# Transformer trunk with stick-breaking attention, differential attention, dense FFN, routed experts

A Trainium2 kernel in Tile, and a series of changes to it. Each change is traced through the code, then its result is given.

The kernel keeps the 256 by 1024 hidden state in `h` and runs four parts: stick-breaking attention, a dense feed-forward layer, differential attention and eight routed experts, with a second expert pass under `tc.If(n_most > 128)`. `Stream` loads weights on the sync queue into `raws`; ScalarE and VectorE split each into `w_hi` and `w_lo`, and `mm3` forms each product with these weights from three matmuls. `Clockwork` interleaves the side work: each `work.tick()` in a projection runs the queued calls whose step has come, sorted by step and then by queue number, so code order decides what is issued before what. PSUM is divided into four `mm` tiles, two `z` tiles and one each of `o0` and `o1`, and `xt` gives two slots each to `x_hi` and `x_lo`. Semaphores follow from the order in which the code writes and reads each tile.

## The inputs

The reference program's inputs, by name, type and shape:

~~~text
x: float32 [1, 256, 1024]
sb_norm_g: float32 [1, 1024]
sb_w_qkv: float32 [1, 1024, 3072]
sb_w_o: float32 [1, 1024, 1024]
kv_norm_g: float32 [1024]
diff_w_kv: float32 [1024, 2048]
diff_norm_g: float32 [1, 1024]
diff_w_q: float32 [1, 1024, 1024]
diff_lambda_q1: float32 [1, 64]
diff_lambda_k1: float32 [1, 64]
diff_lambda_q2: float32 [1, 64]
diff_lambda_k2: float32 [1, 64]
diff_subln_g: float32 [1, 128]
diff_w_o: float32 [1, 1024, 1024]
ffn_norm_g: float32 [2, 1024]
dense_w_gate_up: float32 [1, 1024, 5632]
dense_w_down: float32 [1, 2816, 1024]
moe_w_router: float32 [1, 1024, 8]
moe_w_gate_up: float32 [1, 8, 1024, 7168]
moe_w_down: float32 [1, 8, 3584, 1024]
final_norm_g: float32 [1024]
~~~

## The kernel

This version passes the check below.

~~~python
import math
from contextlib import ExitStack
import numpy as np
import concourse.bass as bass
import concourse.tile as tile
from concourse import mybir
from concourse._compat import with_exitstack
F32 = mybir.dt.float32
F32R = mybir.dt.float32r
I32 = mybir.dt.int32
AF = mybir.ActivationFunctionType
ALU = mybir.AluOpType
AX = mybir.AxisListType
PSUM = bass.MemoryType.PSUM
D = 1024
S = 256
FF = 2816
NE = 8
FE = 3584
EPS = 1e-5
LAMBDA_INIT = 0.8 - 0.6 * math.exp(-0.3)
BIG = 2.0 ** 100
RAW_BUFS = 9
SPLIT_BUFS = 4
_WIDTHS = [("ident", 128), ("mask_a", 128), ("mask_b", 128), ("neg_tri", 128), ("neg_one", 128), ("one", 128),
           ("before", 128), ("slots", 256), ("cos", 32), ("sin", 32), ("less", 64)]
_COLS, _at = {}, 0
for _n, _w in _WIDTHS:
    _COLS[_n] = (_at, _w)
    _at += _w
N_CONST = _at
def make_consts():
    c = np.zeros((128, N_CONST), np.float32)
    def put(name, a):
        lo, w = _COLS[name]
        c[:, lo:lo + w] = np.broadcast_to(a, (128, w))
    i = np.arange(128)
    put("ident", np.eye(128))
    put("mask_a", np.where(i[:, None] < i[None, :], 0.0, -BIG))
    put("mask_b", np.where(i[None, :] <= i[:, None], 0.0, -BIG))
    put("neg_tri", np.where(i[:, None] >= i[None, :], -1.0, 0.0))
    put("neg_one", -1.0)
    put("one", 1.0)
    put("before", i[:, None] < i[None, :])
    put("slots", np.arange(256)[None, :])
    inv = np.float32(500000.0) ** (-np.arange(0, 16, 2, dtype=np.float32) / np.float32(16))
    ang = np.arange(S, dtype=np.float32)[:, None] * inv[None, :].astype(np.float32)
    cos, sin = np.cos(ang), np.sin(ang)
    put("cos", np.concatenate([cos, cos], 1).reshape(2, 128, 16).transpose(1, 0, 2).reshape(128, 32))
    put("sin", np.concatenate([-sin, sin], 1).reshape(2, 128, 16).transpose(1, 0, 2).reshape(128, 32))
    e = np.arange(NE)
    put("less", (e[None, :] < e[:, None]).reshape(1, 64))
    return c
class Clockwork:
    def __init__(self):
        self.now, self.n, self.due = 0, 0, []
    def later(self, steps, fn, *a):
        self.at(self.now + steps, fn, *a)
    def at(self, step, fn, *a):
        self.due.append((step, self.n, fn, a))
        self.n += 1
    def tick(self):
        self.now += 1
        ready = sorted(x[:2] + (k,) for k, x in enumerate(self.due) if x[0] <= self.now)
        for _, n, _ in ready:
            k = next(k for k, x in enumerate(self.due) if x[1] == n)
            _, _, fn, a = self.due.pop(k)
            fn(*a)
    def flush(self):
        while self.due:
            self.tick()
class Stream:
    def __init__(self, nc, raws, parts, items):
        self.nc, self.raws, self.parts, self.items = nc, raws, parts, items
        self.raw, self.split = {}, {}
        self.loaded = self.done = self.used = 0
    def start(self, n=RAW_BUFS):
        while self.loaded < min(n, len(self.items)):
            self._load()
    def _load(self):
        if self.loaded < len(self.items):
            ap = self.items[self.loaded][0]
            t = self.raws.tile([128, ap.shape[1], ap.shape[2]], F32, name="raw")
            self.nc.sync.dma_start(t, ap)
            self.raw[self.loaded] = t
            self.loaded += 1
    def _split(self):
        i, half = divmod(self.done, 2)
        t, by_column = self.raw[i], self.items[i][1]
        a, b = t.shape[1], t.shape[2]
        if by_column:
            b //= 2
            src = t[:, :, half * b:(half + 1) * b]
        else:
            a //= 2
            src = t[:, half * a:(half + 1) * a]
        hi = self.parts.tile([128, a, b], F32R, name="w_hi")
        lo = self.parts.tile([128, a, b], F32R, name="w_lo")
        self.nc.scalar.copy(hi, src)
        self.nc.vector.tensor_tensor(lo, src, hi.bitcast(F32), op=ALU.subtract)
        self.split[self.done] = (hi, lo)
        self.done += 1
        if half:
            del self.raw[i]
            self._load()
    def next(self, ahead=SPLIT_BUFS - 1):
        while self.done < min(self.used + 1 + ahead, 2 * len(self.items)):
            self._split()
        self.used += 1
        return self.split.pop(self.used - 1)
@with_exitstack
def trunk(ctx: ExitStack, tc: tile.TileContext, a, cst, out, dbg=None):
    nc = tc.nc
    dbg = dbg or {}
    ctx.enter_context(tc.manual_schedule())
    consts = ctx.enter_context(tc.tile_pool(name="consts", bufs=1))
    raws = ctx.enter_context(tc.tile_pool(name="raws", bufs=RAW_BUFS))
    parts = ctx.enter_context(tc.tile_pool(name="parts", bufs=SPLIT_BUFS))
    work = Clockwork()
    def up(w, col, width=512):
        v = w[:, col:col + width].rearrange("(c p) f -> p c f", p=128)
        n = 2048 // width
        return [(v[:, k:k + n], False) for k in range(0, 8, n)]
    def down(w, row, rows, by_column):
        v = w[row:row + rows].rearrange("(c p) f -> p c f", p=128)
        if by_column and rows == 512:
            return [(v[:, :, n * 512:(n + 1) * 512], False) for n in range(2)]
        return [(v[:, k:k + 2], by_column) for k in range(0, rows // 128, 2)]
    wqkv, wo_a = a["sb_w_qkv"][0], a["sb_w_o"][0]
    wkv, wq, wo_b = a["diff_w_kv"], a["diff_w_q"][0], a["diff_w_o"][0]
    wgu, wd = a["dense_w_gate_up"][0], a["dense_w_down"][0]
    egu, ed = a["moe_w_gate_up"][0], a["moe_w_down"][0]
    f_chunks = [(f, min(512, FF - f)) for f in range(0, FF, 512)]
    def o_loads(w):
        v = w.rearrange("(c p) f -> p c f", p=128)
        return [(v[:, 4 * k:4 * k + 4, n * 512:(n + 1) * 512], False) for k in range(2) for n in range(2)]
    items = []
    for part, g in ((0, 0), (1, 0), (0, 1), (1, 1), (2, 0), (2, 1)):
        items += up(wqkv, part * D + g * 512)
    items += o_loads(wo_a)
    for k in range(len(f_chunks) + 1):
        if k < len(f_chunks):
            f, n = f_chunks[k]
            items += up(wgu, f, n) + up(wgu, FF + f, n)
        if k:
            items += down(wd, *f_chunks[k - 1], True)
    for g in range(2):
        items += up(wq, g * 512) + up(wkv, g * 512)
    for g in range(2):
        items += up(wkv, D + g * 512)
    items += o_loads(wo_b)
    def moe_items():
        r = []
        order = [(e, f) for e in range(NE) for f in range(0, FE, 512)]
        for k in range(len(order) + 1):
            if k < len(order):
                e, f = order[k]
                r += up(egu[e], f) + up(egu[e], FE + f)
            if k:
                e, f = order[k - 1]
                r += down(ed[e], f, 512, False)
        return r
    items += moe_items()
    h = consts.tile([128, 2, D], F32)
    C = consts.tile([128, N_CONST], F32)
    grow = consts.tile([64, 128], F32)
    grow0 = consts.tile([32, 128], F32)
    ident_r = consts.tile([128, 128], F32R)
    mask_ra = consts.tile([128, 256], F32R)
    mask_rb = consts.tile([128, 256], F32R)
    gcol = consts.tile([128, 64], F32)
    half_neg = consts.tile([128, 16], F32)
    lam_in = consts.tile([128, 4, 64], F32)
    wr = consts.tile([128, 8, NE], F32)
    pos = consts.tile([128, 2, NE], F32)
    rg = consts.tile([128, 2, NE, 2], F32)
    most_i = consts.tile([128, 1], I32)
    def const(name):
        lo, w = _COLS[name]
        return C[:, lo:lo + w]
    ident = const("ident")
    nc.vector.memset(grow, 0.0)
    nc.vector.memset(grow0, 0.0)
    nc.vector.memset(half_neg, -0.5)
    x_in = a["x"][0].rearrange("(t p) d -> p t d", p=128)
    W = Stream(nc, raws, parts, items)
    gains = [a["sb_norm_g"][0], a["ffn_norm_g"][0], a["kv_norm_g"], a["diff_norm_g"][0]]
    nc.scalar.dma_start(grow0[0:8], gains[0].rearrange("(c p) -> c p", p=128))
    nc.sync.dma_start(h[:, :, :512], x_in[:, :, :512])
    nc.scalar.dma_start(ident, cst[:, :128])
    W.start(1)
    nc.sync.dma_start(h[:, :, 512:], x_in[:, :, 512:])
    W.start(2)
    for k in range(1, 4):
        nc.scalar.dma_start(grow[8 * k:8 * k + 8], gains[k].rearrange("(c p) -> c p", p=128))
    nc.scalar.dma_start(grow[32:33], a["diff_subln_g"])
    W.start(3)
    nc.sync.dma_start(C[:, 128:], cst[:, 128:])
    W.start()
    nc.scalar.preload_act_table_set("natural_log_exp_and_others")
    for k, n in enumerate(["q1", "k1", "q2", "k2"]):
        nc.gpsimd.dma_start(lam_in[:, k], a[f"diff_lambda_{n}"].to_broadcast([128, 64]))
    nc.gpsimd.dma_start(wr, a["moe_w_router"][0].rearrange("(c p) e -> p c e", p=128))
    def late_consts():
        p = zt()
        nc.tensor.transpose(p[:, :64], grow, ident[:64, :64])
        nc.vector.tensor_copy(gcol[:, 8:], p[:, 8:64])
        nc.scalar.copy(ident_r, ident)
        for k in range(2):
            nc.scalar.copy(mask_ra[:, k * 128:(k + 1) * 128], const("mask_a"))
            nc.scalar.copy(mask_rb[:, k * 128:(k + 1) * 128], const("mask_b"))
    rms = ctx.enter_context(tc.tile_pool(name="rms", bufs=2))
    def rsqrt(dst, ss, n, width):
        m = rms.tile([128, 16], F32, name="ms")
        nc.vector.tensor_scalar(m[:, :n], ss, 1.0 / width, EPS, op0=ALU.mult, op1=ALU.add)
        nc.gpsimd.tensor_tensor(dst, m[:, :n], half_neg[:, :n], op=ALU.pow)
    def row_scale(r, rq=None):
        ss = rms.tile([128, 2, 2], F32, name="ss")
        for n in range(2):
            squares(ss, n)
        finish_scale(ss, r, rq)
    def squares(ss, n):
        for t in range(2):
            sq = rms.tile([128, 512], F32, name="sq", bufs=1)
            nc.scalar.activation(sq, h[:, t, n * 512:(n + 1) * 512], AF.Square, accum_out=ss[:, n, t:t + 1])
    def finish_scale(ss, r, rq=None):
        nc.vector.tensor_tensor(ss[:, 0], ss[:, 0], ss[:, 1], op=ALU.add)
        rsqrt(r, ss[:, 0], 2, D)
        if rq is not None:
            nc.vector.tensor_scalar(rq, r, 0.125, None, op0=ALU.mult)
    def new_r():
        return rms.tile([128, 2], F32, name="r"), rms.tile([128, 2], F32, name="rq")
    mm = ctx.enter_context(tc.tile_pool(name="mm", bufs=4, space=PSUM))
    zp = ctx.enter_context(tc.tile_pool(name="z", bufs=2, space=PSUM))
    op = ctx.enter_context(tc.tile_pool(name="o", bufs=1, space=PSUM))
    def zt():
        return zp.tile([128, 512], F32, name="z")
    def mt():
        return mm.tile([128, 512], F32, name="mm")
    def mm3(p, xh, xl, wh, wl, start, stop):
        nc.tensor.matmul(p, xh, wh, start=start, stop=False)
        nc.tensor.matmul(p, xh, wl, start=False, stop=False)
        nc.tensor.matmul(p, xl, wh, start=False, stop=stop)
    def split_t(ps, src, dsts, c0, scale):
        p = ps()
        pv = p.rearrange("p (c n) -> p c n", c=2)
        for c in range(2):
            for t in range(2):
                nc.tensor.transpose(pv[:, c, t * 128:(t + 1) * 128], src(t, c), ident)
        for hi, lo, g in dsts:
            if g is None:
                nc.scalar.copy(hi[:, c0:c0 + 2], pv)
                nc.vector.tensor_tensor(lo[:, c0:c0 + 2], pv, hi[:, c0:c0 + 2].bitcast(F32), op=ALU.subtract)
                continue
            for c in range(2):
                col = gcol[:, g + scale * c:g + scale * c + 1]
                nc.scalar.activation(hi[:, c0 + c], pv[:, c], AF.Copy, scale=col)
                nc.vector.scalar_tensor_tensor(lo[:, c0 + c], pv[:, c], col, hi[:, c0 + c].bitcast(F32),
                                               op0=ALU.mult, op1=ALU.subtract)
    def to_t(nat, dst, t):
        p = mt().rearrange("p (c n) -> p c n", c=4)
        for c in range(4):
            nc.tensor.transpose(p[:, c], nat[:, t, c * 128:(c + 1) * 128], ident)
        if t:
            nc.vector.tensor_copy(dst[:, :, t * 128:(t + 1) * 128], p)
        else:
            nc.scalar.copy(dst[:, :, t * 128:(t + 1) * 128], p)
    def project(mm, xh, xl, width=512, nsub=4):
        ps = [mm.tile([128, 512], F32, name="mm") for _ in range(2)]
        a_n = 8 // nsub
        for s in range(nsub):
            wh, wl = W.next()
            for t in range(2):
                for k in range(a_n):
                    c = a_n * s + k
                    mm3(ps[t][:, :width], xh[:, c, t * 128:(t + 1) * 128], xl[:, c, t * 128:(t + 1) * 128],
                        wh[:, k], wl[:, k], c == 0, c == 7)
                work.tick()
        return ps
    def transpose_h(ps, dsts, half):
        for q in range(2):
            transpose_q(ps, dsts, 2 * half + q)
    def transpose_q(ps, dsts, q):
        c0 = 2 * q
        split_t(ps, lambda t, c: h[:, t, (c0 + c) * 128:(c0 + c + 1) * 128],
                [(hi, lo, g + c0) for hi, lo, g in dsts], c0, 1)
    def transpose_later(dsts, half):
        for q in range(2):
            work.later(2 + q, transpose_q, zt, dsts, 2 * half + q)
    def out_project(mm, oh, ol, before_last, between):
        ps = {(n, t): mm.tile([128, 512], F32, name="mm") for n in range(2) for t in range(2)}
        for k in range(2):
            if k:
                before_last()
            for n in range(2):
                for s in range(2):
                    wh, wl = W.next()
                    for t in range(2):
                        for j in range(2):
                            c = 4 * k + 2 * s + j
                            mm3(ps[n, t], oh[:, c, t * 128:(t + 1) * 128], ol[:, c, t * 128:(t + 1) * 128],
                                wh[:, j], wl[:, j], c == 0, c == 7)
                        work.tick()
                if k:
                    for t in range(2):
                        hs = h[:, t, n * 512:(n + 1) * 512]
                        nc.vector.tensor_tensor(hs, ps[n, t], hs, op=ALU.add)
                    between(n)
    xtp = ctx.enter_context(tc.tile_pool(name="xt", bufs=2))
    def new_xt():
        return (xtp.tile([128, 8, S], F32R, name="x_hi"), xtp.tile([128, 8, S], F32R, name="x_lo"))
    with ExitStack() as st:
        qk = st.enter_context(tc.tile_pool(name="qk_a", bufs=2))
        sc = st.enter_context(tc.tile_pool(name="sc_a", bufs=2))
        p = zt()
        nc.tensor.transpose(p[:, :32], grow0, ident[:32, :32])
        nc.vector.tensor_copy(gcol[:, :8], p[:, :8])
        xh, xl = new_xt()
        transpose_h(zt, [(xh, xl, 0)], 0)
        for q in range(2):
            work.later(1 + q, transpose_q, zt, [(xh, xl, 0)], 2 + q)
        r, rq = new_r()
        work.later(4, row_scale, r, rq)
        work.later(6, late_consts)
        oh, ol = new_xt()
        def to_heads(ps, scale, eng, dst):
            nat = qk.tile([128, 2, 512], F32, name="nat", bufs=1)
            for t in range(2):
                if eng == "act":
                    nc.scalar.activation(nat[:, t], ps[t], AF.Copy, scale=scale[:, t:t + 1])
                else:
                    nc.vector.tensor_scalar(nat[:, t], ps[t], scale[:, t:t + 1], None, op0=ALU.mult)
            for t in range(2):
                work.later(2 + t, to_t, nat, dst, t)
        def sb_heads(g, qT, kT, v, first, pace, from_values):
            ws, zs, sps = {}, {}, {}
            ob = {}
            def scores(i):
                pr, r0 = i // 2, 64 * (i % 2)
                z = zs[i] = zt()
                q_, k_ = qT[r0:r0 + 64, pr], kT[r0:r0 + 64, pr]
                nc.tensor.matmul(z.rearrange("p (a b) -> p a b", b=256)[:, :, :128], k_[:, :128],
                                 q_.rearrange("p (a b) -> p a b", b=128), start=True, stop=False,
                                 skip_group_check=True)
                nc.tensor.matmul(z[:, 128:256], k_[:, 128:], q_[:, 128:], start=False, stop=False,
                                 skip_group_check=True)
                nc.tensor.matmul(z[:, :256], ident_r, mask_ra, start=False, stop=False, skip_group_check=True)
                e = sc.tile([128, 384], F32, name="e")
                nc.scalar.activation(e, z[:, :384], AF.Abs)
                nc.scalar.activation(e, e, AF.Exp, scale=-1.0)
                nc.scalar.activation(e, e, AF.Ln, bias=1.0)
                sp = sps[i] = sc.tile([128, 384], F32, name="sp")
                nc.vector.scalar_tensor_tensor(sp, z[:, :384], 0.0, e, op0=ALU.max, op1=ALU.add)
            def weights(i):
                z, sp = zs.pop(i), sps.pop(i)
                nc.tensor.matmul(z[:, :384], const("neg_tri"), sp, start=False, stop=False, skip_group_check=True)
                nc.tensor.matmul(z[:, 256:384], const("neg_one"), sp[:, 128:256], start=False, stop=True,
                                 skip_group_check=True)
                w = ws[i] = qk.tile([128, 384], F32, name="w", bufs=11)
                nc.scalar.activation(w, z[:, :384], AF.Exp)
            def values(i):
                w = ws.pop(i)
                if i == 0:
                    ob[0] = op.tile([128, 512], F32, name="o0")
                    ob[1] = op.tile([128, 512], F32, name="o1")
                c = slice(i * 64, (i + 1) * 64)
                nc.tensor.matmul(ob[0][:, c], w[:, :128], v[:, 0, c], start=i == 0, stop=i == 7,
                                 skip_group_check=True)
                nc.tensor.matmul(ob[1][:, c], w[:, 256:384], v[:, 0, c], start=i == 0, stop=False,
                                 skip_group_check=True)
                nc.tensor.matmul(ob[1][:, c], w[:, 128:256], v[:, 1, c], start=False, stop=i == 7,
                                 skip_group_check=True)
            def finish():
                nat = qk.tile([128, 2, 512], F32, name="nat", bufs=1)
                nc.scalar.copy(nat[:, 0], ob[0])
                nc.vector.tensor_copy(nat[:, 1], ob[1])
                def turn(q):
                    split_t(zt if g else mt, lambda t, c: nat[:, t, (2 * q + c) * 128:(2 * q + c + 1) * 128],
                            [(oh, ol, None)], 4 * g + 2 * q, 0)
                for q in range(2):
                    work.later(1 + q, turn, q)
            for i in range(8):
                k = int(pace * i)
                work.at(first + k, scores, i)
                work.at(first + k + 2, weights, i)
                last = max(first + k + 5, from_values + i // 2)
                work.at(last, values, i)
            work.at(last + 1, finish)
        base = work.now
        vs = [qk.tile([128, 2, 512], F32, name="v") for _ in range(2)]
        for g in range(2):
            qT = qk.tile([128, 4, S], F32, name="qT")
            kT = qk.tile([128, 4, S], F32, name="kT")
            to_heads(project(mm, xh, xl), rq, "act", qT)
            to_heads(project(mm, xh, xl), r, "dve", kT)
            sb_heads(g, qT, kT, vs[g], base + 20 + 16 * g, 2 - 0.25 * g, base + 41 + 8 * g)
        for v in vs:
            ps = project(mm, xh, xl)
            nc.scalar.activation(v[:, 0], ps[0], AF.Copy, scale=r[:, 0:1])
            nc.vector.tensor_scalar(v[:, 1], ps[1], r[:, 1:2], None, op0=ALU.mult)
        x2 = new_xt()
        out_project(mm, oh, ol, work.flush, lambda n: transpose_later([x2 + (8,)], n))
        xh, xl = x2
        nc.scalar.preload_act_table(AF.Silu)
    if "h1" in dbg:
        nc.sync.dma_start(dbg["h1"].rearrange("(t p) d -> p t d", p=128), h)
    with ExitStack() as st:
        fb = st.enter_context(tc.tile_pool(name="f_sb", bufs=2))
        r, _ = new_r()
        work.later(5, row_scale, r)
        hts = {}
        def dense_down(k, after):
            ht, hl = hts.pop(k)
            n_c = f_chunks[k][1] // 128
            for n in range(2):
                ps = [mm.tile([128, 512], F32, name="mm") for _ in range(2)]
                for s in range(n_c // 2):
                    wh, wl = W.next()
                    for t in range(2):
                        for j in range(2):
                            c = 2 * s + j
                            mm3(ps[t], ht[:, c, t * 128:(t + 1) * 128], hl[:, c, t * 128:(t + 1) * 128],
                                wh[:, j], wl[:, j], c == 0, c == n_c - 1)
                        work.tick()
                for t in range(2):
                    hs = h[:, t, n * 512:(n + 1) * 512]
                    nc.vector.tensor_tensor(hs, ps[t], hs, op=ALU.add)
                after(n)
        def turn_f(sg, ht, hl, q):
            split_t(zt, lambda t, c: sg[:, t, (2 * q + c) * 128:(2 * q + c + 1) * 128],
                    [(ht, hl, None)], 2 * q, 0)
        n_f = len(f_chunks)
        xk, xq = new_xt(), None
        for k in range(n_f + 1):
            if k < n_f:
                n = f_chunks[k][1]
                nsub = 4 if n == 512 else 2
                pg = project(mm, xh, xl, n, nsub)
                sg = fb.tile([128, 2, 512], F32, name="sg")
                for t in range(2):
                    nc.scalar.activation(sg[:, t, :n], pg[t][:, :n], AF.Silu, scale=r[:, t:t + 1])
                pu = project(mm, xh, xl, n, nsub)
                for t in range(2):
                    nc.vector.scalar_tensor_tensor(sg[:, t, :n], pu[t][:, :n], r[:, t:t + 1], sg[:, t, :n],
                                                   op0=ALU.mult, op1=ALU.mult)
                ht = fb.tile([128, 4, S], F32R, name="ht_hi")
                hl = fb.tile([128, 4, S], F32R, name="ht_lo")
                hts[k] = (ht, hl)
                for q in range(n // 256):
                    work.later(2 + q, turn_f, sg, ht, hl, q)
            else:
                xq = new_xt()
                nc.scalar.preload_act_table(AF.Exp)
            if k:
                last = k == n_f
                dense_down(k - 1, (lambda n: transpose_later([xq + (24,), xk + (16,)], n)) if last
                           else (lambda n: None))
    if "h2" in dbg:
        nc.sync.dma_start(dbg["h2"].rearrange("(t p) d -> p t d", p=128), h)
    with ExitStack() as st:
        qk = st.enter_context(tc.tile_pool(name="qk_b", bufs=2))
        sc = st.enter_context(tc.tile_pool(name="sc_b", bufs=2))
        r, rq = new_r()
        work.later(5, row_scale, r, rq)
        lam = sc.tile([128, 4], F32, name="lam", bufs=1)
        ls = sc.tile([128, 64], F32, name="ls", bufs=1)
        for k in range(2):
            nc.vector.scalar_tensor_tensor(ls, lam_in[:, 2 * k], 1.0, lam_in[:, 2 * k + 1], op0=ALU.mult,
                                           op1=ALU.mult, accum_out=lam[:, k:k + 1])
        nc.scalar.activation(lam[:, :2], lam[:, :2], AF.Exp)
        nc.vector.tensor_tensor(lam[:, 2:3], lam[:, 1:2], lam[:, 0:1], op=ALU.subtract)
        nc.vector.tensor_scalar(lam[:, 3:4], lam[:, 2:3], -LAMBDA_INIT, None, op0=ALU.add)
        neg_lam = lam[:, 3:4]
        oT = []
        cos4 = const("cos").rearrange("p (t o n) -> p t o n", t=2, o=1)
        sin4 = const("sin").rearrange("p (t o n) -> p t o n", t=2, o=1)
        def to_rotary(ps, scale, dst):
            nat = qk.tile([128, 2, 512], F32, name="nat", bufs=1)
            nc.scalar.activation(nat[:, 0], ps[0], AF.Copy, scale=scale[:, 0:1])
            nc.vector.tensor_scalar(nat[:, 1], ps[1], scale[:, 1:2], None, op0=ALU.mult)
            x4 = nat.rearrange("p t (n d) -> p t n d", d=64)
            rot = sc.tile([128, 2, 8, 16], F32, name="rot", bufs=1)
            nc.vector.tensor_tensor(rot[:, :, :, :8], x4[:, :, :, 8:16],
                                    sin4[:, :, :, :8].to_broadcast([128, 2, 8, 8]), op=ALU.mult)
            nc.vector.tensor_tensor(rot[:, :, :, 8:], x4[:, :, :, :8],
                                    sin4[:, :, :, 8:].to_broadcast([128, 2, 8, 8]), op=ALU.mult)
            nc.vector.tensor_tensor(x4[:, :, :, :16], x4[:, :, :, :16],
                                    cos4.to_broadcast([128, 2, 8, 16]), op=ALU.mult)
            nc.vector.tensor_tensor(x4[:, :, :, :16], x4[:, :, :, :16], rot, op=ALU.add)
            for t in range(2):
                work.later(3 + t, to_t, nat, dst, t)
        tiles = (slice(0, 128), slice(128, 384))
        def diff_heads(g, qT, kT, v, first, pace, from_values):
            es, ws, ob, wts = {}, {}, {}, {}
            def scores(i, j):
                if j == 0:
                    es[i] = ([sc.tile([128, 384], F32, name=f"e{k}", bufs=4 - 2 * k) for k in range(2)],
                             sc.tile([128, 4], F32, name="m"), sc.tile([128, 4], F32, name="s"))
                e, m, s = es[i]
                z = zt()
                q_, k_ = qT[64 * j:64 * j + 64, i], kT[64 * j:64 * j + 64, i]
                nc.tensor.matmul(z[:, :128], q_[:, :128], k_[:, :128], start=True, stop=False, skip_group_check=True)
                nc.tensor.matmul(z[:, 128:384], q_[:, 128:], k_, start=False, stop=False, skip_group_check=True)
                nc.tensor.matmul(z.rearrange("p (a b) -> p a b", b=256)[:, :, :128], ident_r,
                                 mask_rb.rearrange("p (a b) -> p a b", a=2), start=False, stop=True,
                                 skip_group_check=True)
                for t in range(2):
                    nc.vector.tensor_reduce(m[:, 2 * j + t:2 * j + t + 1], z[:, tiles[t]], axis=AX.X,
                                            op=ALU.max, negate=True)
                    nc.scalar.activation(e[j][:, tiles[t]], z[:, tiles[t]], AF.Exp,
                                         bias=m[:, 2 * j + t:2 * j + t + 1], accum_out=s[:, 2 * j + t:2 * j + t + 1])
            def weights(i):
                e, _, s = es.pop(i)
                c = sc.tile([128, 4], F32, name="c")
                nc.vector.reciprocal(c, s)
                nc.vector.tensor_scalar(c[:, 2:], c[:, 2:], neg_lam, None, op0=ALU.mult)
                for t in range(2):
                    e0, e1 = e[0][:, tiles[t]], e[1][:, tiles[t]]
                    nc.vector.tensor_scalar(e1, e1, c[:, 2 + t:3 + t], None, op0=ALU.mult)
                    nc.vector.scalar_tensor_tensor(e0, e0, c[:, t:t + 1], e1, op0=ALU.mult, op1=ALU.add)
                ws[i] = e[0]
            def turn(i):
                w = ws.pop(i)
                z = zt() if g else mt()
                for c in range(3):
                    nc.tensor.transpose(z[:, c * 128:(c + 1) * 128], w[:, c * 128:(c + 1) * 128], ident)
                wt = wts[i] = qk.tile([128, 384], F32, name="wt", bufs=7)
                nc.scalar.copy(wt, z[:, :384])
            def values(i):
                w = wts.pop(i)
                if i == 0:
                    ob[0] = op.tile([128, 512], F32, name="o0")
                    ob[1] = op.tile([128, 512], F32, name="o1")
                c = slice(i * 128, (i + 1) * 128)
                nc.tensor.matmul(ob[0][:, c], w[:, :128], v[:, 0, c], start=i == 0, stop=i == 3,
                                 skip_group_check=True)
                nc.tensor.matmul(ob[1][:, c], w[:, 128:256], v[:, 0, c], start=i == 0, stop=False,
                                 skip_group_check=True)
                nc.tensor.matmul(ob[1][:, c], w[:, 256:384], v[:, 1, c], start=False, stop=i == 3,
                                 skip_group_check=True)
            def finish():
                nat = qk.tile([128, 2, 512], F32, name="nat", bufs=1)
                ss = sc.tile([128, 8], F32, name="oss")
                ro = sc.tile([128, 8], F32, name="ro")
                sq = sc.tile([128, 128], F32, name="osq", bufs=1)
                for t in range(2):
                    for i in range(4):
                        nc.scalar.activation(sq, ob[t][:, i * 128:(i + 1) * 128], AF.Square,
                                             accum_out=ss[:, 4 * t + i:4 * t + i + 1])
                rsqrt(ro, ss, 8, 128)
                nc.vector.tensor_scalar(ro, ro, 1.0 - LAMBDA_INIT, None, op0=ALU.mult)
                for t in range(2):
                    nc.vector.tensor_tensor(nat[:, t].rearrange("p (i d) -> p i d", d=128),
                                            ob[t].rearrange("p (i d) -> p i d", d=128),
                                            ro[:, 4 * t:4 * t + 4, None].to_broadcast([128, 4, 128]), op=ALU.mult)
                def turn_o(q):
                    split_t(zt if g else mt, lambda t, c: nat[:, t, (2 * q + c) * 128:(2 * q + c + 1) * 128],
                            [(oT[0], oT[1], 32)], 4 * g + 2 * q, 0)
                for q in range(2):
                    work.later(2 + q, turn_o, q)
            for i in range(4):
                k = int(pace * i)
                for j in range(2):
                    work.at(first + k + j, scores, i, j)
                work.at(first + k + 2, weights, i)
                work.at(first + k + 5, turn, i)
                last = max(first + k + 7, from_values + i // 2)
                work.at(last, values, i)
            work.at(last + 1, finish)
        base = work.now
        vs = [qk.tile([128, 2, 512], F32, name="v") for _ in range(2)]
        for g in range(2):
            qT = qk.tile([128, 4, S], F32, name="qT")
            kT = qk.tile([128, 4, S], F32, name="kT")
            to_rotary(project(mm, *xq), rq, qT)
            if g:
                oT.extend(new_xt())
            to_rotary(project(mm, *xk), r, kT)
            diff_heads(g, qT, kT, vs[g], base + 21 + 16 * g, 4 - 1.5 * g, base + 41 + 8 * g)
        for v in vs:
            ps = project(mm, *xk)
            nc.scalar.activation(v[:, 0], ps[0], AF.Copy, scale=r[:, 0:1])
            nc.vector.tensor_scalar(v[:, 1], ps[1], r[:, 1:2], None, op0=ALU.mult)
        gn = qk.tile([128, 2, 512], F32, name="qT")
        nc.gpsimd.dma_start(gn.rearrange("p n d -> p (n d)"), a["ffn_norm_g"][1:2].to_broadcast([128, D]))
        hg = []
        ss = rms.tile([128, 2, 2], F32, name="ss")
        hgs = {}
        pls = []
        def norm_half(n):
            if not pls:
                pls.append(op.tile([128, 512], F32, name="o0"))
            hgs[n] = qk.tile([128, 2, 512], F32, name="kT")
            for t in range(2):
                nc.vector.tensor_tensor(hgs[n][:, t], h[:, t, n * 512:(n + 1) * 512], gn[:, n], op=ALU.mult)
            squares(ss, n)
        def logits_half(n):
            xt = qk.tile([128, 2, 4, 128], F32, name="v")
            for t in range(2):
                p = zt().rearrange("p (c n) -> p c n", c=4)
                for c in range(4):
                    nc.tensor.transpose(p[:, c], hgs[n][:, t, c * 128:(c + 1) * 128], ident)
                if t:
                    nc.vector.tensor_copy(xt[:, t], p)
                else:
                    nc.scalar.copy(xt[:, t], p)
            for t in range(2):
                for c in range(4):
                    nc.tensor.matmul(pls[0][:, 8 * t:8 * t + 8], xt[:, t, c], wr[:, 4 * n + c],
                                     start=n == 0 and t == 0 and c == 0, stop=n == 1 and c == 3,
                                     skip_group_check=True)
        def split_half(n):
            if not hg:
                hg.extend(x.rearrange("p c k -> p (c k)").rearrange("p (t d) -> p t d", t=2) for x in new_xt())
            hg_hi, hg_lo = hg
            for t in range(2):
                cols = slice(n * 512, (n + 1) * 512)
                nc.scalar.copy(hg_hi[:, t, cols], hgs[n][:, t])
                nc.vector.tensor_tensor(hg_lo[:, t, cols], hgs[n][:, t], hg_hi[:, t, cols].bitcast(F32),
                                        op=ALU.subtract)
        def after_o(n):
            if n == 0:
                work.later(1, norm_half, 0)
                work.later(3, logits_half, 0)
                work.later(3, split_half, 0)
            else:
                norm_half(1)
        out_project(mm, *oT, work.flush, after_o)
        work.flush()
        logits_half(1)
        r, _ = new_r()
        finish_scale(ss, r)
        lg = sc.tile([128, 2, NE], F32, name="lg", bufs=1)
        for t in range(2):
            nc.vector.tensor_scalar(lg[:, t], pls[0][:, 8 * t:8 * t + 8], r[:, t:t + 1], None, op0=ALU.mult)
        li = lg[:, :, :, None].to_broadcast([128, 2, NE, NE])
        lj = lg[:, :, None, :].to_broadcast([128, 2, NE, NE])
        gtr = sc.tile([128, 2, NE, NE], F32, name="gtr", bufs=1)
        eqr = sc.tile([128, 2, NE, NE], F32, name="eqr", bufs=1)
        less = const("less").rearrange("p (o i j) -> p o i j", o=1, i=NE).to_broadcast([128, 2, NE, NE])
        nc.vector.tensor_tensor(eqr, lj, li, op=ALU.is_equal)
        nc.vector.tensor_tensor(eqr, eqr, less, op=ALU.mult)
        nc.vector.tensor_tensor(gtr, lj, li, op=ALU.is_gt)
        nc.vector.tensor_tensor(gtr, gtr, eqr, op=ALU.add)
        rank = sc.tile([128, 2, NE], F32, name="rank", bufs=1)
        nc.vector.tensor_reduce(rank, gtr, axis=AX.X, op=ALU.add)
        sel = sc.tile([128, 2, NE], F32, name="sel", bufs=1)
        nc.vector.tensor_scalar(sel, rank, 2.0, None, op0=ALU.is_lt)
        pc = op.tile([128, 512], F32, name="o1")
        for t in range(2):
            o = pc[:, 8 * t:8 * t + 8]
            nc.tensor.matmul(o, const("before"), sel[:, t], start=t == 0, stop=not t, skip_group_check=True)
        nc.tensor.matmul(pc[:, 8:16], const("one"), sel[:, 0], start=False, stop=True, skip_group_check=True)
        for t in range(2):
            nc.tensor.matmul(pc[:, 16:24], const("one"), sel[:, t], start=False, stop=bool(t), skip_group_check=True)
        sel2 = sel.rearrange("p t e -> p (t e)")
        pos2 = pos.rearrange("p t e -> p (t e)")
        nc.vector.scalar_tensor_tensor(pos2, pc[:, :16], 1.0, sel2, op0=ALU.add, op1=ALU.mult)
        nc.vector.tensor_scalar(pos2, pos2, -1.0, None, op0=ALU.add)
        def gates():
            most = sc.tile([128, 1], F32, name="most", bufs=1)
            nc.vector.tensor_reduce(most, pc[:, 16:24], axis=AX.X, op=ALU.max)
            nc.vector.tensor_copy(most_i, most)
            top = sc.tile([128, 2], F32, name="top", bufs=1)
            tot = sc.tile([128, 2], F32, name="tot", bufs=1)
            nc.vector.tensor_reduce(top, lg, axis=AX.X, op=ALU.max, negate=True)
            for t in range(2):
                nc.scalar.activation(lg[:, t], lg[:, t], AF.Exp, bias=top[:, t:t + 1])
            nc.scalar.preload_act_table(AF.Silu)
            nc.vector.tensor_tensor(lg, lg, sel, op=ALU.mult)
            nc.vector.tensor_reduce(tot, lg, axis=AX.X, op=ALU.add)
            nc.vector.reciprocal(tot, tot)
            for t in range(2):
                nc.vector.tensor_copy(rg[:, t, :, 0], r[:, t:t + 1].to_broadcast([128, NE]))
                nc.vector.tensor_scalar(rg[:, t, :, 1], lg[:, t], tot[:, t:t + 1], None, op0=ALU.mult)
        split_half(1)
        hg_hi, hg_lo = hg
        gates()
    if "h3" in dbg:
        nc.sync.dma_start(dbg["h3"].rearrange("(t p) d -> p t d", p=128), h)
    eb = ctx.enter_context(tc.tile_pool(name="expert", bufs=2))
    x_all = [x.rearrange("p c (e n) -> p e c n", e=2) for x in new_xt()]
    def gt():
        return zt()
    def tt():
        return mm.tile([128, 512], F32, name="mm")
    gf = eb.tile([128, D], F32, name="gf", bufs=1)
    nc.gpsimd.dma_start(gf, a["final_norm_g"].rearrange("(o d) -> o d", o=1).to_broadcast([128, D]))
    def experts(slot0, W, tick_hook=None):
        chunks = [(e, f) for e in range(NE) for f in range(0, FE, 512)]
        per = FE // 512
        xs, acc, hts = {}, {}, {}
        def choose(e):
            x = xs[e] = {}
            x["s"] = eb.tile([128, 2, 128], F32R, name="pick")
            x["st"] = eb.tile([128, 2, 128], F32R, name="pick_t")
            x["hi"], x["lo"] = (v[:, e % 2] for v in x_all)
            x["rg"] = eb.tile([128, 2], F32, name="rge")
            slots = const("slots")[:, slot0:slot0 + 128]
            for t in range(2):
                nc.vector.tensor_scalar(x["s"][:, t], slots, pos[:, t, e:e + 1], None, op0=ALU.is_equal)
        def gather(e, q):
            x = xs[e]
            p = gt().rearrange("p (c n) -> p c n", c=4)
            n = 0
            for c in range(4):
                col = slice((4 * q + c) * 128, (4 * q + c + 1) * 128)
                for src in (hg_hi, hg_lo):
                    for t in range(2):
                        nc.tensor.matmul(p[:, c], src[:, t, col], x["s"][:, t], start=n == 0, stop=n % 4 == 3,
                                         skip_group_check=True)
                        n += 1
            hi, lo = x["hi"][:, 4 * q:4 * q + 4], x["lo"][:, 4 * q:4 * q + 4]
            nc.scalar.copy(hi, p)
            nc.vector.tensor_tensor(lo, p, hi.bitcast(F32), op=ALU.subtract)
        def slot_scales(e):
            x = xs[e]
            p = gt()
            s = x["s"].bitcast(F32)
            for t in range(2):
                nc.tensor.matmul(p[:, :2], s[:, t], rg[:, t, e], start=t == 0, stop=bool(t), skip_group_check=True)
            for t in range(2):
                nc.tensor.transpose(p[:, 128 * (t + 1):128 * (t + 2)], s[:, t], ident)
            nc.vector.tensor_copy(x["rg"], p[:, :2])
            nc.scalar.copy(x["st"], p[:, 128:384].rearrange("p (t n) -> p t n", t=2))
        def half_project(x):
            p = mm.tile([128, 512], F32, name="mm")
            for s in range(4):
                wh, wl = W.next()
                for k in range(2):
                    c = 2 * s + k
                    mm3(p, x["hi"][:, c], x["lo"][:, c], wh[:, k], wl[:, k], c == 0, c == 7)
                work.tick()
            return p
        def turn(k, hh):
            p = tt().rearrange("p (c n) -> p c n", c=4)
            for c in range(4):
                nc.tensor.transpose(p[:, c], hh[:, c * 128:(c + 1) * 128], ident)
            hi = eb.tile([128, 4, 128], F32R, name="he_hi")
            lo = eb.tile([128, 4, 128], F32R, name="he_lo")
            hts[k] = (hi, lo)
            nc.scalar.copy(hi, p)
            nc.vector.tensor_tensor(lo, p, hi.bitcast(F32), op=ALU.subtract)
        def expert_down(k):
            e, f = chunks[k]
            if f == 0:
                acc[e] = [op.tile([128, 512], F32, name=f"o{n}") for n in range(2)]
            hi, lo = hts.pop(k)
            for j in range(4):
                wh, wl = W.next()
                for n in range(2):
                    cols = slice(n * 512, (n + 1) * 512)
                    mm3(acc[e][n], hi[:, j], lo[:, j], wh[:, 0, cols], wl[:, 0, cols], f == 0 and j == 0,
                        f == FE - 512 and j == 3)
                work.tick()
        def give_back(e):
            x, ps = xs.pop(e), acc.pop(e)
            yh = eb.tile([128, D], F32R, name="ye_hi", bufs=1)
            yl = eb.tile([128, D], F32R, name="ye_lo", bufs=1)
            gate = x["rg"][:, 1:2]
            for n in range(2):
                cols = slice(n * 512, (n + 1) * 512)
                nc.scalar.activation(yh[:, cols], ps[n], AF.Copy, scale=gate)
                nc.vector.scalar_tensor_tensor(yl[:, cols], ps[n], gate, yh[:, cols].bitcast(F32), op0=ALU.mult,
                                               op1=ALU.subtract)
            def put(n, t):
                cols = slice(n * 512, (n + 1) * 512)
                p = gt()
                nc.tensor.matmul(p, x["st"][:, t], yh[:, cols], start=True, stop=False)
                nc.tensor.matmul(p, x["st"][:, t], yl[:, cols], start=False, stop=True)
                nc.vector.tensor_tensor(h[:, t, cols], p, h[:, t, cols], op=ALU.add)
            for n in range(2):
                for t in range(2):
                    work.later(2 + 2 * n + t, put, n, t)
        def prepare(e, at):
            work.later(at, choose, e)
            work.later(at + 1, gather, e, 0)
            work.later(at + 3, gather, e, 1)
            work.later(at + 5, slot_scales, e)
        choose(0)
        gather(0, 0)
        gather(0, 1)
        slot_scales(0)
        for k in range(len(chunks) + 1):
            if k < len(chunks):
                e, f = chunks[k]
                x = xs[e]
                if f == 512 * (per - 2) and e + 1 < NE:
                    prepare(e + 1, 1)
                pg = half_project(x)
                sg = eb.tile([128, 512], F32, name="sge")
                nc.scalar.activation(sg, pg, AF.Silu, scale=x["rg"][:, 0:1])
                pu = half_project(x)
                nc.vector.scalar_tensor_tensor(sg, pu, x["rg"][:, 0:1], sg, op0=ALU.mult, op1=ALU.mult)
                work.later(3, turn, k, sg)
            else:
                work.tick()
            if k:
                expert_down(k - 1)
                if chunks[k - 1][1] == FE - 512:
                    give_back(chunks[k - 1][0])
        work.flush()
    experts(0, W)
    if "h4" in dbg:
        nc.sync.dma_start(dbg["h4"].rearrange("(t p) d -> p t d", p=128), h)
    n_most = nc.values_load(most_i[0:1, 0:1], min_val=0, max_val=S)
    with tc.If(n_most > 128):
        again = Stream(nc, raws, parts, moe_items())
        again.start()
        experts(128, again)
    r, _ = new_r()
    row_scale(r)
    for t in range(2):
        nc.vector.scalar_tensor_tensor(h[:, t], h[:, t], r[:, t:t + 1], gf, op0=ALU.mult, op1=ALU.mult)
        nc.sync.dma_start(out[0, t * 128:(t + 1) * 128], h[:, t])
_INS = ["x", "sb_norm_g", "sb_w_qkv", "sb_w_o", "kv_norm_g", "diff_w_kv", "diff_norm_g", "diff_w_q",
        "diff_lambda_q1", "diff_lambda_k1", "diff_lambda_q2", "diff_lambda_k2", "diff_subln_g", "diff_w_o",
        "ffn_norm_g", "dense_w_gate_up", "dense_w_down", "moe_w_router", "moe_w_gate_up", "moe_w_down",
        "final_norm_g"]
def kernel(**inputs):
    import concourse.bacc as bacc
    from concourse.bass_utils import run_bass_kernel_spmd
    nc = bacc.Bacc("TRN2", target_bir_lowering=False, num_devices=1)
    arrays = {f"in_{n}": np.ascontiguousarray(inputs[n]) for n in _INS}
    arrays["in_consts"] = make_consts()
    aps = {k: nc.dram_tensor(k, v.shape, mybir.dt.from_np(v.dtype), kind="ExternalInput").ap()
           for k, v in arrays.items()}
    out = nc.dram_tensor("out", (1, S, D), F32, kind="ExternalOutput").ap()
    with tile.TileContext(nc) as tc:
        trunk(tc, {n: aps[f"in_{n}"] for n in _INS}, aps["in_consts"], out)
    r = run_bass_kernel_spmd(nc, [arrays], core_ids=[0])
    return r.results[0]["out"]
~~~

## The check

Each version is built for the chip and then run in the instruction-level simulator with its race detector on. The run must end, and the outputs must be finite and agree with the reference within bounds. A version can fail by a data race (a PSUM bank conflict among them), a semaphore race, a deadlock, NaN or inf, wrong values, a read of memory that it has not written, or a refusal by the build. The simulator fills memory that was never written with NaN and refuses most reads of bytes that still belong to an earlier tile. Tile gives a tile its slot at its first write; tiles of one tag take their slots in the order in which the code first writes them, while other ready work may be reordered; a deadlock over slots is found when the kernel is built.

## Change 1, to the kernel above

~~~diff
--- before.py
+++ after.py
@@ -540,19 +540,20 @@
                                  skip_group_check=True)
             def finish():
                 nat = qk.tile([128, 2, 512], F32, name="nat", bufs=1)
-                ss = sc.tile([128, 8], F32, name="oss")
                 ro = sc.tile([128, 8], F32, name="ro")
-                sq = sc.tile([128, 128], F32, name="osq", bufs=1)
                 for t in range(2):
-                    for i in range(4):
-                        nc.scalar.activation(sq, ob[t][:, i * 128:(i + 1) * 128], AF.Square,
-                                             accum_out=ss[:, 4 * t + i:4 * t + i + 1])
-                rsqrt(ro, ss, 8, 128)
-                nc.vector.tensor_scalar(ro, ro, 1.0 - LAMBDA_INIT, None, op0=ALU.mult)
-                for t in range(2):
-                    nc.vector.tensor_tensor(nat[:, t].rearrange("p (i d) -> p i d", d=128),
-                                            ob[t].rearrange("p (i d) -> p i d", d=128),
-                                            ro[:, 4 * t:4 * t + 4, None].to_broadcast([128, 4, 128]), op=ALU.mult)
+                    sq = rms.tile([128, 512], F32, name="sq", bufs=1)
+                    ss = sc.tile([128, 4], F32, name="oss")
+                    nc.scalar.activation(sq, ob[t], AF.Square)
+                    nc.vector.tensor_reduce(ss, sq.rearrange("p (i d) -> p i d", d=128), axis=AX.X, op=ALU.add)
+                    rsqrt(ro[:, 4 * t:4 * t + 4], ss, 4, 128)
+                def scaled():
+                    nc.vector.tensor_scalar(ro, ro, 1.0 - LAMBDA_INIT, None, op0=ALU.mult)
+                    for t in range(2):
+                        nc.vector.tensor_tensor(nat[:, t].rearrange("p (i d) -> p i d", d=128),
+                                                ob[t].rearrange("p (i d) -> p i d", d=128),
+                                                ro[:, 4 * t:4 * t + 4, None].to_broadcast([128, 4, 128]), op=ALU.mult)
+                work.later(2, scaled)
                 def turn_o(q):
                     split_t(zt if g else mt, lambda t, c: nat[:, t, (2 * q + c) * 128:(2 * q + c + 1) * 128],
                             [(oT[0], oT[1], 32)], 4 * g + 2 * q, 0)
~~~

The change makes `finish` in `diff_heads` square each `ob[t]` in one activation, sum it with `tensor_reduce`, and move the scaling into `scaled`, queued two steps later. Two things are to be checked: whether `scaled` reads `ob` before the next tiles of tags `o0` and `o1` are first written, and whether `scaled` writes `nat` before `turn_o` transposes it.

Steps count from `base`. For g=0, `values(3)` sits at max(21 + 12 + 7, 41 + 1) = 42, so `finish` runs at 43 and `work.later(2, scaled)` puts the last reads of `ob` at 45. The g=1 call queues `values(0)`, which makes the next `o0` and `o1`, at max(37 + 7, 49) = 49. For g=1, `values(3)` is at 51, `finish` at 52 and `scaled` at 54. The next `o0` is written by `logits_half` and the next `o1` by the `pc` matmuls, both after the flush at step 56. Each single slot has its last reader issued before its next writer.

`work.later(2 + q, turn_o, q)` puts `turn_o(0)` at the step of `scaled`, 45 or 54. `tick` sorts on `x[:2]`, the step and then the queue number, and `scaled` is queued first, so both halves of `nat` are written before the first transpose. The single `nat` slot is taken in `scaled`; its earlier readers are `to_t` at 36 for g=0 and `turn_o(1)` at 46 for g=1.

Verdict: it passes the check.

Result: the version passed the check.

## Change 2, to the kernel above

~~~diff
--- before.py
+++ after.py
@@ -383,9 +383,8 @@
                 k = int(pace * i)
                 work.at(first + k, scores, i)
                 work.at(first + k + 2, weights, i)
-                last = max(first + k + 5, from_values + i // 2)
-                work.at(last, values, i)
-            work.at(last + 1, finish)
+                work.at(max(first + k + 5, from_values + i), values, i)
+            work.at(max(first + k + 5, from_values + i) + 1, finish)
         base = work.now
         vs = [qk.tile([128, 2, 512], F32, name="v") for _ in range(2)]
         for g in range(2):
~~~

The change spaces the `values` calls of `sb_heads` one step apart instead of two per step, and queues `finish` one step after the last of them. Two things are to be checked: whether every `w` tile finds a slot among its `bufs=11` before a `weights` call writes it, and whether `turn` writes each chunk of `oh` and `ol` before `out_project` reads it.

Steps count from `base`. A `w` tile is written in `weights` and last read in `values`. The eight `weights` calls of g=0 fall at 22 to 36, those of g=1 at 38, 39, 41, 43 and later; the `values` calls of g=0 now fall at 41 + i, 41 to 48. Ten tiles are live at 39. At 41 the earlier-queued `values(0)` frees one before `weights(2)` of g=1 takes one, and the count never passes ten of eleven.

Each `project` ticks eight times, so the six of them end at step 48, and `out_project` issues its first `mm3`, on chunk 0 of `oh`, before tick 49. With i = 7, `finish` is queued at max(39, 48) + 1 = 49, and `turn` at 50 and 51 writes chunks 0 to 3. `before_last()` runs only under `if k:`, after the k = 0 reads.

The Trainium skill's page "TensorE: Matmul & The Clock Gate" states that matmuls start and complete in program order, so the transposes that `turn` issues come behind that matmul. It reads bytes of `oh` that no instruction has written.

Verdict: it reads memory that it has not written, or goes out of bounds.

Result: the version read memory that it had not written, or went out of bounds.

~~~text
RuntimeError: Attempt to read data for sbuf tensor x_hi_162 (id: 33) accessed memory that's uninitialized
~~~

## Change 3, on top of change 1

~~~diff
--- before.py
+++ after.py
@@ -491,7 +491,7 @@
                 work.later(3 + t, to_t, nat, dst, t)
         tiles = (slice(0, 128), slice(128, 384))
         def diff_heads(g, qT, kT, v, first, pace, from_values):
-            es, ws, ob, wts = {}, {}, {}, {}
+            es, zs, ws, ob, wts = {}, {}, {}, {}, {}
             def scores(i, j):
                 if j == 0:
                     es[i] = ([sc.tile([128, 384], F32, name=f"e{k}", bufs=4 - 2 * k) for k in range(2)],
@@ -504,6 +504,10 @@
                 nc.tensor.matmul(z.rearrange("p (a b) -> p a b", b=256)[:, :, :128], ident_r,
                                  mask_rb.rearrange("p (a b) -> p a b", a=2), start=False, stop=True,
                                  skip_group_check=True)
+                zs[i, j] = z
+            def exps(i, j):
+                e, m, s = es[i]
+                z = zs.pop((i, j))
                 for t in range(2):
                     nc.vector.tensor_reduce(m[:, 2 * j + t:2 * j + t + 1], z[:, tiles[t]], axis=AX.X,
                                             op=ALU.max, negate=True)
@@ -563,9 +567,10 @@
                 k = int(pace * i)
                 for j in range(2):
                     work.at(first + k + j, scores, i, j)
-                work.at(first + k + 2, weights, i)
-                work.at(first + k + 5, turn, i)
-                last = max(first + k + 7, from_values + i // 2)
+                    work.at(first + k + j + 1, exps, i, j)
+                work.at(first + k + 4, weights, i)
+                work.at(first + k + 6, turn, i)
+                last = max(first + k + 8, from_values + i // 2)
                 work.at(last, values, i)
             work.at(last + 1, finish)
         base = work.now
@@ -577,7 +582,7 @@
             if g:
                 oT.extend(new_xt())
             to_rotary(project(mm, *xk), r, kT)
-            diff_heads(g, qT, kT, vs[g], base + 21 + 16 * g, 4 - 1.5 * g, base + 41 + 8 * g)
+            diff_heads(g, qT, kT, vs[g], base + 24 + 14 * g, 3.5 - g, base + 42 + 8 * g)
         for v in vs:
             ps = project(mm, *xk)
             nc.scalar.activation(v[:, 0], ps[0], AF.Copy, scale=r[:, 0:1])
~~~

The change splits the max and exponential out of `scores` in `diff_heads` into `exps`, one step later, and shifts `weights`, `turn`, `values` and the group timing. Two things are to be checked: whether each new `z` tile finds one of its two slots released by earlier-issued readers, and whether `e1`, `m` and `s` of one head are released before their slots are rewritten.

For each head the code queues `scores` and `exps` for j = 0, then for j = 1, then `weights`, `turn` and `values`, and `tick` sorts equal steps by queue number. So `exps(i, 0)` reads its `z` before `scores(i, 1)` writes the next. For g=1, first is 38 and k is 0, 2, 5, 7: `scores` of the next head falls at 40, 43, 45, and `exps(i, 1)` at 40, 42, 45 comes ahead of it. There `turn` takes a `z` at 44 and 46 while one from 43 or 45 is unread: two tiles, two slots. Its copy and then `exps` are issued before `scores(i, 1)` of that step. For g=0 the spacing is wider and `turn` uses `mt()`.

For g=1, `m` and `s` are first written at 39, 41, 44, 46. `m` is last read at 40, 42, 45, 47, and `s` in `weights` at 42, 44, 47, 49, so the third and fourth writes find slots freed by 42 and 44. `e1` is first written at 40, 42, 45, 47 and last read by the same `weights` calls. `weights(3)` of g=0 is at 38, ahead of all these.

Verdict: it passes the check.

Result: the version passed the check.

## Change 4, on top of change 3

~~~diff
--- before.py
+++ after.py
@@ -130,7 +130,7 @@
     wkv, wq, wo_b = a["diff_w_kv"], a["diff_w_q"][0], a["diff_w_o"][0]
     wgu, wd = a["dense_w_gate_up"][0], a["dense_w_down"][0]
     egu, ed = a["moe_w_gate_up"][0], a["moe_w_down"][0]
-    f_chunks = [(f, min(512, FF - f)) for f in range(0, FF, 512)]
+    f_chunks = [(0, 256)] + [(f, 512) for f in range(256, FF, 512)]
     def o_loads(w):
         v = w.rearrange("(c p) f -> p c f", p=128)
         return [(v[:, 4 * k:4 * k + 4, n * 512:(n + 1) * 512], False) for k in range(2) for n in range(2)]
@@ -214,11 +214,8 @@
         m = rms.tile([128, 16], F32, name="ms")
         nc.vector.tensor_scalar(m[:, :n], ss, 1.0 / width, EPS, op0=ALU.mult, op1=ALU.add)
         nc.gpsimd.tensor_tensor(dst, m[:, :n], half_neg[:, :n], op=ALU.pow)
-    def row_scale(r, rq=None):
-        ss = rms.tile([128, 2, 2], F32, name="ss")
-        for n in range(2):
-            squares(ss, n)
-        finish_scale(ss, r, rq)
+    def new_ss():
+        return rms.tile([128, 2, 2], F32, name="ss")
     def squares(ss, n):
         for t in range(2):
             sq = rms.tile([128, 512], F32, name="sq", bufs=1)
@@ -320,7 +317,10 @@
         for q in range(2):
             work.later(1 + q, transpose_q, zt, [(xh, xl, 0)], 2 + q)
         r, rq = new_r()
-        work.later(4, row_scale, r, rq)
+        ss = new_ss()
+        work.later(3, squares, ss, 0)
+        work.later(4, squares, ss, 1)
+        work.later(5, finish_scale, ss, r, rq)
         work.later(6, late_consts)
         oh, ol = new_xt()
         def to_heads(ps, scale, eng, dst):
@@ -399,7 +399,11 @@
             nc.scalar.activation(v[:, 0], ps[0], AF.Copy, scale=r[:, 0:1])
             nc.vector.tensor_scalar(v[:, 1], ps[1], r[:, 1:2], None, op0=ALU.mult)
         x2 = new_xt()
-        out_project(mm, oh, ol, work.flush, lambda n: transpose_later([x2 + (8,)], n))
+        ss = new_ss()
+        def after_a(n):
+            transpose_later([x2 + (8,)], n)
+            work.later(4, squares, ss, n)
+        out_project(mm, oh, ol, work.flush, after_a)
         xh, xl = x2
         nc.scalar.preload_act_table(AF.Silu)
     if "h1" in dbg:
@@ -407,7 +411,7 @@
     with ExitStack() as st:
         fb = st.enter_context(tc.tile_pool(name="f_sb", bufs=2))
         r, _ = new_r()
-        work.later(5, row_scale, r)
+        work.later(6, finish_scale, ss, r)
         hts = {}
         def dense_down(k, after):
             ht, hl = hts.pop(k)
@@ -430,7 +434,11 @@
             split_t(zt, lambda t, c: sg[:, t, (2 * q + c) * 128:(2 * q + c + 1) * 128],
                     [(ht, hl, None)], 2 * q, 0)
         n_f = len(f_chunks)
-        xk, xq = new_xt(), None
+        xk, xq = new_xt(), []
+        ss_b = new_ss()
+        def after_f(n):
+            transpose_later([tuple(xq) + (24,)], n)
+            work.later(4, squares, ss_b, n)
         for k in range(n_f + 1):
             if k < n_f:
                 n = f_chunks[k][1]
@@ -449,27 +457,30 @@
                 for q in range(n // 256):
                     work.later(2 + q, turn_f, sg, ht, hl, q)
             else:
-                xq = new_xt()
+                xq.extend(new_xt())
                 nc.scalar.preload_act_table(AF.Exp)
             if k:
                 last = k == n_f
-                dense_down(k - 1, (lambda n: transpose_later([xq + (24,), xk + (16,)], n)) if last
-                           else (lambda n: None))
+                dense_down(k - 1, after_f if last else lambda n: None)
     if "h2" in dbg:
         nc.sync.dma_start(dbg["h2"].rearrange("(t p) d -> p t d", p=128), h)
     with ExitStack() as st:
         qk = st.enter_context(tc.tile_pool(name="qk_b", bufs=2))
         sc = st.enter_context(tc.tile_pool(name="sc_b", bufs=2))
         r, rq = new_r()
-        work.later(5, row_scale, r, rq)
+        work.later(6, finish_scale, ss_b, r, rq)
+        for q in range(4):
+            work.later(4 + q, transpose_q, zt, [xk + (16,)], q)
         lam = sc.tile([128, 4], F32, name="lam", bufs=1)
         ls = sc.tile([128, 64], F32, name="ls", bufs=1)
-        for k in range(2):
-            nc.vector.scalar_tensor_tensor(ls, lam_in[:, 2 * k], 1.0, lam_in[:, 2 * k + 1], op0=ALU.mult,
-                                           op1=ALU.mult, accum_out=lam[:, k:k + 1])
-        nc.scalar.activation(lam[:, :2], lam[:, :2], AF.Exp)
-        nc.vector.tensor_tensor(lam[:, 2:3], lam[:, 1:2], lam[:, 0:1], op=ALU.subtract)
-        nc.vector.tensor_scalar(lam[:, 3:4], lam[:, 2:3], -LAMBDA_INIT, None, op0=ALU.add)
+        def lambdas():
+            for k in range(2):
+                nc.vector.scalar_tensor_tensor(ls, lam_in[:, 2 * k], 1.0, lam_in[:, 2 * k + 1], op0=ALU.mult,
+                                               op1=ALU.mult, accum_out=lam[:, k:k + 1])
+            nc.scalar.activation(lam[:, :2], lam[:, :2], AF.Exp)
+            nc.vector.tensor_tensor(lam[:, 2:3], lam[:, 1:2], lam[:, 0:1], op=ALU.subtract)
+            nc.vector.tensor_scalar(lam[:, 3:4], lam[:, 2:3], -LAMBDA_INIT, None, op0=ALU.add)
+        work.later(12, lambdas)
         neg_lam = lam[:, 3:4]
         oT = []
         cos4 = const("cos").rearrange("p (t o n) -> p t o n", t=2, o=1)
@@ -562,7 +573,7 @@
                     split_t(zt if g else mt, lambda t, c: nat[:, t, (2 * q + c) * 128:(2 * q + c + 1) * 128],
                             [(oT[0], oT[1], 32)], 4 * g + 2 * q, 0)
                 for q in range(2):
-                    work.later(2 + q, turn_o, q)
+                    work.later(4 + q, turn_o, q)
             for i in range(4):
                 k = int(pace * i)
                 for j in range(2):
@@ -815,7 +826,10 @@
         again.start()
         experts(128, again)
     r, _ = new_r()
-    row_scale(r)
+    ss = new_ss()
+    for n in range(2):
+        squares(ss, n)
+    finish_scale(ss, r)
     for t in range(2):
         nc.vector.scalar_tensor_tensor(h[:, t], h[:, t], r[:, t:t + 1], gf, op0=ALU.mult, op1=ALU.mult)
         nc.sync.dma_start(out[0, t * 128:(t + 1) * 128], h[:, t])
~~~

The change puts the 256-wide entry first in `f_chunks`, spreads `squares` and `finish_scale` over separate steps, and defers the `xk` transposes, `lambdas` and `turn_o`. Two things are to be checked: whether `xk` is fully written, in a released slot, before `project(mm, *xk)` reads it, and whether `r` and all chunks of `x2` are written before the first `f_chunks` entry reads them.

Call F the step where the last `dense_down` ends. `work.later(4 + q, transpose_q, zt, [xk + (16,)], q)` writes all of `xk` at F+4 to F+7. `project(mm, *xq)` ticks eight times, so `project(mm, *xk)` starts after F+8. The earlier `oh` and `x2` had their last readers issued before the final `dense_down`, so both slots are released.

Call E the step where the first `out_project` ends. `after_a(1)` queues chunks 4 and 5 of `x2` at E+2 and chunks 6 and 7 at E+3. The first entry is now 256 wide, so `nsub` is 2 and `a_n` is 4: s = 0 uses ticks E+1 and E+2, then s = 1, t = 0 reads chunks 4 to 7 before tick E+3. Chunk 6 is read before its transpose is issued. `x2` was first written while `oh` was still being read, so it lies in the slot of the first `xh`, whose bytes chunk 6 still holds.

`r` is a second fault: `AF.Silu` reads it at E+4, and `finish_scale` is queued at E+6. That activation needs `pg`, hence the chunk 6 matmuls, so the stale `x2` read is met first.

Verdict: it reads memory that it has not written, or goes out of bounds.

Result: the version read memory that it had not written, or went out of bounds.

~~~text
RuntimeError: Attempt to read data for sbuf tensor x_hi_971 (id: 166) accessed memory that's potentially conflicting with
  - x_hi_140 (line 308, id: 29)
~~~
